# A change to a kernel

A Trainium2 kernel in raw Bass. Each change is traced through the code before it is run; then its result is given, and at the end why.

## The inputs

From the reference program:

~~~python
D_MODEL = 1024
BATCH = 1
SEQ = 512
DEPTH = 1
MOBA_HEADS = 8
MOBA_HEAD_DIM = 64
MOBA_BLOCK = 256
MOBA_TOPK = 3
MOBA_Q_CHUNK = 16
MOBA_WIDTH = MOBA_HEADS * MOBA_HEAD_DIM
DIFF_HEADS = 4
DIFF_HEAD_DIM = 64
DIFF_Q_BLOCK = 128
DIFF_WIDTH = DIFF_HEADS * 2 * DIFF_HEAD_DIM
N_BRANCHES = 2
IN_COLS = 3 * MOBA_WIDTH + 3 * DIFF_WIDTH + N_BRANCHES * D_MODEL
D_FF = -(-8 * D_MODEL // (3 * 256)) * 256
NORM_EPS = 1e-6
SUBLN_EPS = 1e-5
ALIBI_MAX_BIAS = 8.0
NEG = -1e30
GLA_HEADS = 4
GLA_DK = 64
GLA_DV = 128
GLA_GATE_RANK = 16
GLA_GATE_TAU = 16.0
GLA_CHUNK = 64
GLA_QK = GLA_HEADS * GLA_DK
GLA_V = GLA_HEADS * GLA_DV
ATTN_HEADS = 8
ATTN_HEAD_DIM = 64
ATTN_DIM = ATTN_HEADS * ATTN_HEAD_DIM
DILATED_PAIRS = ((128, 1), (512, 4), (2048, 16))
ATTN_BLOCK = 128
MIX_WIDTH = GLA_V + ATTN_DIM
IN_SPLITS = (GLA_QK, GLA_QK, GLA_V, GLA_V, GLA_GATE_RANK, ATTN_DIM, ATTN_DIM, ATTN_DIM)
IN_WIDTH = sum(IN_SPLITS)
D_FF_2 = 2816
CONV_WIDTH = 3
N_MOD = 6
EPS = 1e-6
def setup_inputs(seed=0):
    out = dict(first_inputs(seed))
    for name, value in second_inputs(seed + 1).items():
        if name != "x":
            out[name + "_2"] = value
    return out
def setup_inputs(seed=0):
    import zlib
    import numpy as np
    out = dict(_drawn_inputs(seed))
    spreads = {}
    factors = {'lam_q1': 29.962,
     'b_ada_2': 3.995,
     'norm1_g_2': 8.0,
     'gla_w_gate_2': 2.951,
     'gla_b_gate_2': 40.913,
     'gla_norm_g_2': 8.0,
     'q_norm_g_2': 8.0,
     'k_norm_g_2': 8.0,
     'norm2_g_2': 8.0,
     'conv_b_2': 8.0}
    for name, (base, spread) in spreads.items():
        noise = np.random.default_rng([zlib.crc32(name.encode()), seed]).standard_normal(out[name].shape)
        drawn = base * np.exp(spread * noise) if base else spread * noise
        out[name] = __import__('jax').numpy.asarray(drawn.astype(out[name].dtype))
    for name, factor in factors.items():
        out[name] = (out[name] * factor).astype(out[name].dtype)
    return out
~~~

## The kernel

This version passes the check below. Parts that the changes do not touch are left out, as marked.

~~~python
from contextlib import ExitStack, contextmanager
import numpy as np
import concourse.bass as bass
from concourse import mybir
F32 = mybir.dt.float32
F32R = mybir.dt.float32r
I32 = mybir.dt.int32
ACT = mybir.ActivationFunctionType
ALU = mybir.AluOpType
P = 128
S = 512
NT = S // P
D = 1024
KD = D // P
FF = 2816
NF = FF // P
SLOTS = 3
KU = 8
# ... lines 19 to 34 left out
def slopes_table():
    moba, diff = slopes_first()
    dil = [2.0 ** (-(h + 1)) for h in range(8)]
    return [float(v) for v in moba] + [float(v) for v in np.repeat(diff, 2)] + dil
VEC_COLS = [("norm_mix_pre_g", 8), ("norm_mix_post_g", 8), ("norm_ffn_pre_g", 8), ("norm_ffn_post_g", 8),
            ("norm1_g_2", 8), ("norm2_g_2", 8), ("b_ada_2", 48), ("gla_b_gate_2", 2), ("diff_subln_g", 1),
            ("gla_norm_g_2", 1), ("c_2", 8), ("conv_b_2", 44), ("conv_w_2", 132), ("q_norm_g_2", 1), ("k_norm_g_2", 1)]
VEC_AT = {}
VECS = 0
# ... lines 44 to 53 stand in the diff
    def next(self, signal, ahead=0, times=1):
        unit, credit = signals[signal.name]
        key = (signal.name, ahead)
        self.n[key] = self.n.get(key, 0) + times
        value = self.n[key] - ahead + credit
        if self.loop is None:
            assert value > 0, f"below 1: {key}"
            return value * unit
        i, per, start = self.loop
        assert key in per, f"not in the loop: {key}"
        assert start[key] + times - ahead + credit > 0, f"starts below 1: {key}"
        return i * (per[key] * unit) + value * unit
    def skip(self, signal, times, ahead=0):
# ... lines 67 to 72 left out
    def repeat(self, times, counts):
        per = {((k[0].name, k[1]) if isinstance(k, tuple) else (k.name, 0)): v for k, v in counts.items()}
        start = {k: self.n.get(k, 0) for k in per}
        with self.eng.Fori(0, times) as i:
            self.loop = (i, per, start)
            yield i
            self.loop = None
        bad = {k: self.n.get(k, 0) - start[k] for k in per
               if self.n.get(k, 0) - start[k] != per[k]}
        assert not bad, f"waits in one iteration: {bad}"
        for k in per:
            self.n[k] = start[k] + per[k] * times
signals = {}
def build(nc, a, out):
    with ExitStack() as ctx:
# ... lines 88 to 100 left out
        def signal(name, unit=1, credit=0):
            sem = ctx.enter_context(nc.semaphore(name))
            signals[sem.name] = (unit, credit)
            return sem
# ... lines 105 to 114 left out
        modc = sb("modc", [48])
# ... lines 116 to 128 left out
        xT = sb("xT", [KD, S])
# ... lines 130 to 133 left out
        h_hi = sb("h_hi", [KD, S], F32R)
        h_lo = sb("h_lo", [KD, S], F32R)
        (oT,), _ = region(h_at, ("oT", [KD, S], F32))
        tmp_at = base[0]
        hbuf = sb("hbuf", [2, S])
        sq = sb("sq", [2, S])
        sqacc = sb("sqacc", [S])
        rstd = sb("rstd", [S])
        big_at = base[0]
        assert big_at + NF * S * 8 <= nc.sbuf_usable_end, (big_at, nc.sbuf_usable_end)
        (f_hi, f_lo), _ = region(big_at, ("f_hi", [NF, S], F32R), ("f_lo", [NF, S], F32R))
# ... lines 145 to 156 left out
        (sil, fbuf, cval, cgate), _ = region(tmp_at, ("sil", [S], F32), ("fbuf", [S], F32), ("cval", [S], F32),
                                             ("cgate", [S], F32))
# ... lines 159 to 176 left out
        bank = [ctx.enter_context(nc.psum_tensor(f"bank{i}", [P, S], F32)) for i in range(8)]
        G0, G1, S0, S1, T0, T1, O0, O1 = bank
        G, SB_, TB, OB = (G0, G1), (S0, S1), (T0, T1), (O0, O1)
# ... lines 180 to 185 left out
        split_ready = [signal(f"split_ready{s}", credit=1) for s in range(SLOTS)]
        unit_done = [signal(f"unit_done{s}", credit=1) for s in range(SLOTS)]
# ... lines 188 to 229 left out
        drained = [signal("drained0", credit=1), signal("drained1", credit=1)]
        drained_x = [signal("drained_x0", credit=1), signal("drained_x1", credit=1)]
        sq_g = [signal("sq_g0"), signal("sq_g1")]
        sq_used = [signal("sq_used0", credit=1), signal("sq_used1", credit=1)]
        silu_r = signal("silu_r", credit=1)
        gate_pre, gate_read, up_read = signal("gate_pre"), signal("gate_read", credit=1), signal("up_read", credit=1)
        x_sq_r = signal("x_sq_r")
        f_f32 = signal("f_f32", credit=1)
        f_hi_r = signal("f_hi_r")
# ... lines 239 to 245 stand in the diff
        z_copied = signal("z_copied")
        z_ln = signal("z_ln")
        gv_staged = signal("gv_staged")
# ... lines 249 to 267 left out
        def col(name, k=0):
            return cols[:, bass.ds(k + VEC_AT[name], 1)]
        block = ctx.enter_context(nc.Block())
        @block.gpsimd
        def _(pool):
            w = Waits(pool)
            step = signal("pool_step")
            def then(ins):
                ins.then_inc(step, 1)
                pool.wait_ge(step, w.next(step))
# ... lines 278 to 292 left out
            def ada_chunk(c, last=False):
                pool.wait_ge(ada_mm, w.next(ada_mm, ahead=1))
# ... lines 295 to 320 left out
        def _(sp):
            w = Waits(sp)
            def load(slot, src, k0=0, k1=KU):
                sp.wait_ge(split_ready[slot], w.next(split_ready[slot], ahead=1))
                sp.dma_start(raw[:, slot, k0:k1, :], src.rearrange("p (k c) -> p k c", c=P)).then_inc(raw_in[slot], 16)
            def tile(name, t, k0=0, k1=KU):
                return a[name][bass.ds(t, 1), :, k0 * P:k1 * P].rearrange("t p n -> (t p) n")
            sp.dma_start(cols[:, :], a["cols"]).then_inc(vec_in, 16)
            sp.dma_start(lamv[:, :, :], a["lam"]).then_inc(vec_in, 16)
            for k in range(0, KD, 2):
                sp.dma_start(xT[:, k:k + 2, :], a["x"][:, k:k + 2, :]).then_inc(x_in[k // 2], 16)
            per3 = {(split_ready[s], 1): 1 for s in range(3)}
# ... lines 333 to 335 left out
            per3 = {(split_ready[s], 1): 1 for s in range(3)}
# ... lines 337 to 342 left out
            def gate_round(c):
                load(0, tile("w_in", 24 + c))
                load(1, tile("w_in", 32 + c))
                load(2, tile("w_branch", c))
            gate_round(0)
            with w.repeat(7, per3) as c:
                gate_round(c + 1)
            def two_tiles(name):
# ... lines 351 to 385 stand in the diff
                sp.wait_ge(drained_x[k % 2], w.next(drained_x[k % 2]))
                sp.dma_start(out[:, k, :], xT[:, k, :]).then_inc(stored, 16)
            sp.wait_ge(stored, 16 * KD)
        @block.tensor
        def _(pe):
            w = Waits(pe)
            for free in (v_turned, ada_mm, *unit_done):
                pe.sem_inc(free, 1)
            def products(to, slot, hi, lo, k0=0, k1=KU, rhs0=0, K=KU, first=0, fresh=False, late=None):
                if k0 == 0:
                    pe.wait_ge(split_ready[slot], w.next(split_ready[slot]))
                for k in range(k0, k1):
                    if fresh:
                        pe.wait_ge(h_ready, w.next(h_ready))
                    if late and k == k1 - 1:
                        pe.wait_ge(late, w.next(late))
                    for n, (wt, act_) in enumerate(((w_hi, hi), (w_hi, lo), (w_lo, hi))):
                        last = pe.matmul(to[:, :], wt[:, slot, k, :], act_[:, rhs0 + k, :],
                                         start=(k == first and n == 0), stop=(k == K - 1 and n == 2))
                return last
            def unit(to, slot, hi, lo, k0=0, k1=KU, **kw):
                last = products(to, slot, hi, lo, k0, k1, **kw)
                if k1 == KU:
                    last.then_inc(unit_done[slot], 1)
            def sum_squares():
                w.skip(sq_g[0], 4)
                w.skip(sq_used[1], 4)
                pe.wait_ge(sq_used[0], w.next(sq_used[0], times=4))
                pe.matmul(S0[:, :], ones[:, :], sqacc[:, :], start=True, stop=False)
                pe.wait_ge(sq_g[1], w.next(sq_g[1], times=4))
                pe.matmul(S0[:, :], ones[:, :], sq[:, 1, :], start=False, stop=True).then_inc(ms_ready, 1)
            def sum_squares_by_tile():
                for k in range(KD):
                    pe.wait_ge(sq_g[k % 2], w.next(sq_g[k % 2]))
                    pe.matmul(S0[:, :], ones[:, :], sq[:, k % 2, :], start=(k == 0),
                              stop=(k == KD - 1)).then_inc(sq_used[k % 2] if k < KD - 1 else ms_ready, 1)
                for g in range(2):
                    w.skip(sq_used[g], 4)
            def two_units(to, slots, squares=False):
                for slot in slots:
                    pe.wait_ge(split_ready[slot], w.next(split_ready[slot]))
                for k in range(KU):
                    pe.wait_ge(h_ready, w.next(h_ready))
                    for g, slot in enumerate(slots):
                        for n, (wt, act_) in enumerate(((w_hi, h_hi), (w_hi, h_lo), (w_lo, h_hi))):
                            last = pe.matmul(to[g][:, :], wt[:, slot, k, :], act_[:, k, :],
                                             start=(k == 0 and n == 0), stop=(k == KU - 1 and n == 2))
                        if k == KU - 1:
                            last.then_inc(unit_done[slot], 1)
                    if squares:
                        pe.wait_ge(x_sq_r, w.next(x_sq_r))
                        last = pe.matmul(S0[:, :], ones[:, :], x_sq[:, k, :], start=(k == 0), stop=(k == KU - 1))
                        if k == KU - 1:
                            last.then_inc(ms_ready, 1)
# ... lines 440 to 459 left out
            def attention(kind, nxt):
# ... lines 461 to 516 left out
                if kind == "diff":
                    pe.wait_ge(y_f32, w.next(y_f32, ahead=1))
                pe.wait_ge(yt_tok, w.next(yt_tok, times=2))
# ... lines 520 to 539 left out
            pe.wait_ge(y_ready, w.next(y_ready, times=KD))
            def gates(first=False):
                pe.wait_ge(siga, w.next(siga, ahead=1))
                if first:
                    w.skip(sigb, 1, ahead=1)
                else:
                    unit(G0, 0, h_hi, h_lo)
                    pe.wait_ge(sigb, w.next(sigb, ahead=1))
                    unit(G1, 1, h_hi, h_lo)
                pe.wait_ge(m_f32, w.next(m_f32, ahead=1))
# ... lines 550 to 552 left out
            with w.repeat(7, {(siga, 1): 1, (sigb, 1): 1, (m_f32, 1): 1,
                              **{split_ready[s]: 1 for s in range(3)}}):
                gates()
            def two_tiles(hi, lo, read, times, late=None):
                def pair(late=None):
                    for s in range(2):
                        pe.wait_ge(read[s], w.next(read[s], ahead=1))
                        unit(G[s], s, hi, lo, late=None if s else late)
                if late:
                    pair(late)
# ... lines 563 to 582 stand in the diff
                    pair()
            pe.wait_ge(m_ready, w.next(m_ready, times=KD - 1))
            pe.wait_ge(siga, w.next(siga, times=8))
            pe.wait_ge(sigb, w.next(sigb, times=8))
            two_tiles(m_hi, m_lo, drained, 3, late=m_ready)
            sum_squares()
            ffn(gate_read, up_read, True)
# ... lines 590 to 596 stand in the diff
                last = pe.matmul(TB[t][:, :], wgate[0:16, P * t:P * t + P], glr[0:16, :], start=True, stop=True)
            last.then_inc(z_done, 1)
            head_bank = (S0, S1, O0, O1)
# ... lines 600 to 606 stand in the diff
                    if h == 0:
                        pe.wait_ge(z_copied, w.next(z_copied, times=2))
                    if h >= 2:
# ... lines 610 to 626 left out
            pe.wait_ge(g_evac, w.next(g_evac, times=2))
            w.skip(k_staged, 8)
            project(0, 3, "dil")
            pe.wait_ge(gv_evac, w.next(gv_evac, times=2))
            pe.wait_ge(lev_read, w.next(lev_read, times=4))
# ... lines 632 to 637 left out
            pe.wait_ge(kb_evac, w.next(kb_evac, times=2))
# ... lines 639 to 686 left out
        def _(act):
# ... lines 688 to 690 left out
            def then(ins):
                ins.then_inc(act_step, 1)
                act.wait_ge(act_step, w.next(act_step))
            def split_hi(s, K=KU):
                act.wait_ge(raw_in[s], w.next(raw_in[s]))
                act.wait_ge(unit_done[s], w.next(unit_done[s], ahead=1))
                act.activation(w_hi[:, s, 0:K, :], raw[:, s, 0:K, :], ACT.Copy).then_inc(hi_ready[s], 1)
# ... lines 698 to 763 left out
            def attention(kind, nxt, i, tile):
# ... lines 765 to 790 left out
                act.activation(y_hi[:, bass.ds(tile, 1), :].rearrange("p a s -> p (a s)"), yf[:, :], ACT.Copy).then_inc(y_hi_r, 1)
# ... lines 792 to 806 left out
            def gates(c, last=False):
                act.wait_ge(unit_done[0], w.next(unit_done[0]))
                act.activation(sig[:, 0, :], G0[:, :], ACT.Sigmoid).then_inc(siga, 1)
                split_hi(0)
                act.wait_ge(unit_done[1], w.next(unit_done[1]))
                act.activation(sig[:, 1, :], G1[:, :], ACT.Sigmoid).then_inc(sigb, 1)
                split_hi(1)
                if not last:
                    split_hi(2)
                act.wait_ge(m_f32, w.next(m_f32))
                act.activation(m_hi[:, bass.ds(c, 1), :].rearrange("p a s -> p (a s)"), mbuf[:, :], ACT.Copy).then_inc(m_hi_r, 1)
            act.preload_act_table_set("sigmoid_and_others")
            with w.repeat(7, {unit_done[0]: 1, unit_done[1]: 1, m_f32: 1,
                              **{raw_in[s]: 1 for s in range(3)}, **{(unit_done[s], 1): 1 for s in range(3)}}) as c:
                gates(c)
# ... lines 822 to 840 stand in the diff
                    square(k, xT[:, k, :])
            inverse_rms()
            for k in range(KD):
# ... lines 844 to 899 stand in the diff
                    act.activation(gq[:, n, :], src, ACT.Copy, scale=0.125).then_inc(g_evac, 1)
                elif n < 4:
                    act.activation(gk[:, n - 2, :], src, ACT.Copy).then_inc(g_evac, 1)
                elif n < 8:
                    if n >= 5:
                        act.wait_ge(gv_turned, w.next(gv_turned))
                    else:
                        act.wait_ge(b_ready, w.next(b_ready, times=2))
# ... lines 908 to 910 left out
                else:
                    act.activation(gres[:, n - 8, :], src, ACT.Copy).then_inc(g_evac, 1)
                split_hi(s)
                if n == 0:
                    act.wait_ge(z_done, w.next(z_done))
                    for t in range(2):
                        z, l = zs[t]
                        act.activation(z[:, :], TB[t][:, :], ACT.Identity, bias=col("gla_b_gate_2", t)).then_inc(z_copied, 1)
                    act.wait_ge(z_copied, w.next(z_copied, times=2))
# ... lines 920 to 928 left out
            act.wait_ge(g_evac, w.next(g_evac, times=13))
            act.activation(gres[:, :, :], gres[:, :, :], ACT.Silu).then_inc(gres_r, 1)
            act.preload_act_table_set("natural_log_exp_and_others")
            def chunk_hi(c):
                act.wait_ge(gy_f32, w.next(gy_f32))
                act.activation(y_hi[:, 0:4, P * c:P * c + P], gyf[:, :].rearrange("p (h q) -> p h q", q=P),
                               ACT.Copy).then_inc(gy_hi, 1)
# ... lines 936 to 950 left out
            split_hi(1)
            chunk_hi(NCH - 1)
            stage_v()
            split_hi(2)
            qk_inverse_rms(1)
            w.skip(t_done, 16)
            with w.repeat(3, {**common, **staging, t_done: 4, qk_ms: 2, act_step: 4}) as i:
                attention("dil", "dil", 0, i + 4)
# ... lines 959 to 990 stand in the diff
            w = Waits(dve)
            for free in (q_taken, k_taken, y_f32, m_f32, *sq_used, f_f32, conv_gd, conv_vd, *drained_x, ada_out, gate_read, up_read,
                         y_ready, m_ready, f_ready, *split_ready, gy_ready):
                dve.sem_inc(free, 1)
            for free in (s_read, yt_tok, h_ready, x_ready):
                dve.sem_inc(free, 2)
            dve.sem_inc(lev_read, 4)
            def then(ins):
                ins.then_inc(dve_step, 1)
                dve.wait_ge(dve_step, w.next(dve_step))
            def at_k(t, k):
                return t[:, bass.ds(k, 1), :].rearrange("p a s -> p (a s)")
            def split_lo(s, K=KU):
                dve.wait_ge(hi_ready[s], w.next(hi_ready[s]))
                dve.tensor_tensor(w_lo[:, s, 0:K, :], raw[:, s, 0:K, :], w_hi[:, s, 0:K, :].bitcast(F32),
                                  ALU.subtract).then_inc(split_ready[s], 1)
# ... lines 1007 to 1010 left out
            def skip_last_square():
                w.skip(sq_g[1], 1)
                w.skip(sq_used[1], 1)
            def add_squares(k):
                dve.wait_ge(sq_g[k % 2], w.next(sq_g[k % 2]))
                dve.tensor_tensor(sqacc[:, :], sqacc[:, :], sq[:, k % 2, :], ALU.add).then_inc(sq_used[k % 2], 1)
                dve.wait_ge(sq_used[k % 2], w.next(sq_used[k % 2]))
            def norm_apply(gain):
                dve.wait_ge(rstd_ready, w.next(rstd_ready))
                def lo(k):
                    dve.wait_ge(n_hi, w.next(n_hi))
                    dve.tensor_tensor(h_lo[:, k, :], hbuf[:, k % 2, :], h_hi[:, k, :].bitcast(F32),
                                      ALU.subtract).then_inc(h_ready, 1)
                for k in range(KD):
                    dve.wait_ge(h_ready, w.next(h_ready, ahead=2))
                    ins = dve.scalar_tensor_tensor(out=hbuf[:, k % 2, :], in0=xT[:, k, :], scalar=gain(k),
                                                   in1=rstd[:, :], op0=ALU.mult, op1=ALU.mult)
                    ins.then_inc(n_f32, 1)
# ... lines 1029 to 1031 left out
            def modulated_lo():
                dve.wait_ge(rstd_ready, w.next(rstd_ready))
                def lo(k):
                    dve.wait_ge(n_hi, w.next(n_hi))
                    dve.tensor_tensor(h_lo[:, k, :], hbuf[:, k % 2, :], h_hi[:, k, :].bitcast(F32),
                                      ALU.subtract).then_inc(h_ready, 1)
                for k in range(KD):
                    dve.wait_ge(h_ready, w.next(h_ready, ahead=2))
                    dve.tensor_tensor(hbuf[:, k % 2, :], xT[:, k, :], rstd[:, :], ALU.mult).then_inc(xr_ready, 1)
                    if k >= 1:
                        lo(k - 1)
                lo(KD - 1)
            def clear_sum():
                then(dve.memset(sqacc[:, :], 0.0))
            def post_norm(gain, then_scaled=None):
                dve.wait_ge(rstd_ready, w.next(rstd_ready))
                def lo(k):
                    dve.wait_ge(n_hi, w.next(n_hi))
                    dve.scalar_tensor_tensor(out=h_lo[:, k, :], in0=xT[:, k, :], scalar=then_scaled(k),
                                             in1=h_hi[:, k, :].bitcast(F32), op0=ALU.mult, op1=ALU.subtract).then_inc(h_ready, 1)
                def scaled(k):
                    dve.wait_ge(x_ready, w.next(x_ready, ahead=2))
                    dve.scalar_tensor_tensor(out=hbuf[:, k % 2, :], in0=oT[:, k, :], scalar=gain(k),
                                             in1=rstd[:, :], op0=ALU.mult, op1=ALU.mult).then_inc(dve_step, 1)
                scaled(0)
                for k in range(KD):
                    if k < KD - 1:
                        scaled(k + 1)
                    dve.wait_ge(dve_step, w.next(dve_step))
                    dve.tensor_tensor(xT[:, k, :], xT[:, k, :], hbuf[:, k % 2, :], ALU.add).then_inc(x_ready, 1)
                    if then_scaled and k >= 1:
                        lo(k - 1)
                if then_scaled:
                    lo(KD - 1)
                    w.skip(h_ready, KD, ahead=2)
                else:
                    skip_squares()
# ... lines 1069 to 1120 left out
            def attention(kind, nxt, rnd, tile):
# ... lines 1122 to 1171 left out
                dve.wait_ge(y_ready, w.next(y_ready, ahead=1))
                if kind == "diff":
                    ins = dve.tensor_scalar(yf[:, :], T1[:, :], subg[:, :], None, ALU.mult)
                else:
                    ins = dve.tensor_copy(yf[:, :], T1[:, :])
                ins.then_inc(y_f32, 1)
# ... lines 1178 to 1181 left out
                dve.tensor_tensor(at_k(y_lo, tile), yf[:, :], at_k(y_hi, tile).bitcast(F32), ALU.subtract).then_inc(y_ready, 1)
# ... lines 1183 to 1193 left out
            def gates(c, last=False):
# ... lines 1195 to 1199 left out
                dve.wait_ge(m_ready, w.next(m_ready, ahead=1))
# ... lines 1201 to 1207 left out
                dve.tensor_tensor(at_k(m_lo, c), mbuf[:, :], at_k(m_hi, c).bitcast(F32), ALU.subtract).then_inc(m_ready, 1)
            with w.repeat(7, {**staging, siga: 1, sigb: 1, unit_done[2]: 1, dve_step: 2, m_f32: 1, (m_ready, 1): 1, m_hi_r: 1,
                              }) as c:
                gates(c)
            gates(7, last=True)
            dve.wait_ge(ada_out, w.next(ada_out, times=8))
            for n, name in enumerate(("norm1_g_2", "norm2_g_2")):
                then(dve.tensor_scalar(mod_a[:, n, :], modc[:, 24 * n + 8:24 * n + 16], 1.0, None, ALU.add))
                then(dve.tensor_tensor(mod_a[:, n, :], mod_a[:, n, :], cols[:, VEC_AT[name]:VEC_AT[name] + 8], ALU.mult))
# ... lines 1217 to 1222 stand in the diff
                    split_lo(g)
# ... lines 1224 to 1286 stand in the diff
                dve.wait_ge(z_ln, w.next(z_ln))
                then(dve.scalar_tensor_tensor(out=l[:, :], in0=z[:, :], scalar=0.0, in1=l[:, :], op0=ALU.min, op1=ALU.subtract))
                for c in range(NCH):
# ... lines 1290 to 1292 left out
            dve.wait_ge(b_ready, w.next(b_ready, times=2))
# ... lines 1294 to 1306 left out
            def level_arg(n):
                e = lev[:, n % 2, :, :]
                if n == 8:
                    b4 = gb[:, :, :].rearrange("p t (c s) -> p (t c) s", s=P)
                    dve.tensor_tensor(e.rearrange("p t (c s) -> p (t c) s", s=P), b4[:, :, P - 1:P].broadcast_to([P, 2 * NCH, P]),
                                      b4, ALU.subtract).then_inc(lev_arg, 1)
# ... lines 1313 to 1317 left out
                dve.tensor_tensor(e1, b1, ref, ALU.subtract).then_inc(lev_arg, 1)
# ... lines 1319 to 1330 left out
            def level_pick(n):
                for h in range(4):
                    dve.wait_ge(lev_read, w.next(lev_read, ahead=4))
                    dve.wait_ge(lev_done, w.next(lev_done))
                    dve.copy_predicated(gacc[:, h, :].rearrange("p (c s) -> p c s", s=P),
                                        masks[:, n:n + 1, :].broadcast_to([P, NCH, P]),
                                        (S0, S1, O0, O1)[h][:, :].rearrange("p (c s) -> p c s", s=P)).then_inc(lev_read, 1)
# ... lines 1338 to 1344 stand in the diff
                    dve.wait_ge(gv_turned, w.next(gv_turned))
                    dve.tensor_copy(gvt[:, :, P * h:P * h + P], TB[h % 2][:, :].rearrange("p (c s) -> p c s", s=P)).then_inc(gv_evac, 1)
                level_pick(n - 4)
                level_mul(n - 3)
            split_lo(1)
            split_lo(2)
# ... lines 1351 to 1354 left out
            dve.wait_ge(dec_exp, w.next(dec_exp, times=2))
# ... lines 1356 to 1360 left out
            def chunk_lo(c):
                dve.wait_ge(gy_hi, w.next(gy_hi))
                dve.tensor_tensor(y_lo[:, 0:4, P * c:P * c + P], gyf[:, :].rearrange("p (h q) -> p h q", q=P),
                                  y_hi[:, 0:4, P * c:P * c + P].bitcast(F32), ALU.subtract).then_inc(gy_ready, 1)
            def chunk_gate(c):
                dve.wait_ge(gy_done, w.next(gy_done))
                dve.wait_ge(gy_ready, w.next(gy_ready, ahead=1))
# ... lines 1368 to 1371 left out
            for c in range(NCH):
# ... lines 1373 to 1385 left out
                for h in range(4):
                    last = dve.tensor_scalar(gon[:, P * h:P * h + P], OB[c % 2][:, P * h:P * h + P], grs[:, c % 2, h:h + 1],
# ... lines 1388 to 1390 left out
            for s in range(3):
                split_lo(s)
            w.skip(a_ready, 16)
            with w.repeat(3, {**common, **staging, a_ready: 8, qk_rs[0]: 1, qk_rs[1]: 1}) as i:
# ... lines 1395 to 1408 stand in the diff
                    split_lo(g)
                    add_squares(g)
            update(0, 6)
# ... lines 1412 to 1419 stand in the diff
                                              in1=to[:, 2:S], op0=ALU.mult, op1=ALU.add))
# ... lines 1421 to 1442 stand in the diff
def kernel(**inputs):
    import concourse.bacc as bacc
    from concourse.bass_utils import run_bass_kernel_spmd
    x = {k: np.asarray(v) for k, v in inputs.items()}
    arrays = {name: column_tiles(x[name][0]) for name in
              ("w_in", "w_out", "w_gate", "w_up", "w_down", "w_out_2", "w_up_2", "w_down_2")}
# ... lines 1449 to 1451 left out
    arrays["w_in_2"] = column_tiles(np.concatenate([w2[:, 0:1536], w2[:, 1536:1664], w2[:, 1552:3088]], axis=1))
# ... lines 1453 to 1474 left out
~~~

## The check

Each version is built for the chip and then run in the instruction-level simulator with its race detector on. The run must end, and the outputs must be finite and agree with the reference within bounds. A version can fail by a data race, a semaphore race, a deadlock, NaN or inf, wrong values, a read of memory that it has not written, or a refusal by the build. The simulator fills memory that was never written with NaN and refuses most reads of bytes that still belong to an earlier tile.

## Change 1, to the kernel above

~~~diff
--- before.py
+++ after.py
@@ -44,10 +44,13 @@
 for _name, _cols in VEC_COLS:
     VEC_AT[_name] = VECS
     VECS += _cols
-PHASES = [("attention", 8, 8, 8), ("gates", 8, 8, 8), ("w_out", 4, 4, 0), ("ffn", NF, NF, 0), ("down", 8, 8, 8),
-          ("gla", 4, 4, 5), ("dilated", 4, 4, 4), ("w_out_2", 4, 4, 0), ("ffn_2", NF, NF, 0), ("down_2", 8, 8, 8)]
+PHASES = [("attention", 8, 8, 8), ("gates", 8, 8, 8), ("w_out", 4, 4, 0), ("ffn", NF, NF - 1, 1), ("down", 8, 8, 8),
+          ("gla", 4, 5, 4), ("dilated", 4, 4, 4), ("w_out_2", 4, 4, 0), ("ffn_2", NF, NF - 1, 1), ("down_2", 8, 8, 8)]
 UNITS_BEFORE = {name: [sum(p[1 + s] for p in PHASES[:n]) for s in range(SLOTS)]
                 for n, (name, *_) in enumerate(PHASES)}
+DOWN = (1, 0, 2)
+def gla_slot(n):
+    return -n % SLOTS
 class Waits:
     def __init__(self, eng):
         self.eng, self.n, self.loop = eng, {}, None
@@ -239,7 +242,7 @@
         f_ready = signal("f_ready", credit=1)
         conv_g, conv_v = signal("conv_g"), signal("conv_v")
         conv_gd, conv_vd = signal("conv_gd", credit=1), signal("conv_vd", credit=1)
-        conv_first = signal("conv_first")
+        conv_first, conv_up = signal("conv_first"), signal("conv_up")
         wg_in = signal("wg_in", 16)
         g_evac = signal("g_evac")
         z_done = signal("z_done")
@@ -351,35 +354,40 @@
                 with w.repeat(4, {(split_ready[0], 1): 1, (split_ready[1], 1): 1}) as c:
                     for s in range(2):
                         load(s, tile(name, c * 2 + s))
-            def ffn_rounds(gate, up, up0):
-                with w.repeat(NF, {(split_ready[0], 1): 1, (split_ready[1], 1): 1}) as j:
-                    load(0, tile(gate, j))
-                    load(1, tile(up, up0 + j))
             def down_unit(name, c, s):
                 k0, k1 = s * KU, min(NF, s * KU + KU)
                 load(s, tile(name, c, k0, k1), 0, k1 - k0)
-            def down_rounds(name, first=0):
-                with w.repeat(KD - first, per3) as c:
-                    for s in range(3):
-                        down_unit(name, c + first, s)
+            def ffn_rounds(gate, up, up0, down):
+                load(0, tile(gate, 0))
+                load(1, tile(up, up0 + 1))
+                down_unit(down, 0, 2)
+                with w.repeat(NF - 2, {(split_ready[0], 1): 1, (split_ready[1], 1): 1}) as j:
+                    load(0, tile(gate, j + 1))
+                    load(1, tile(up, j + (up0 + 2)))
+                load(0, tile(gate, NF - 1))
+            def down_rounds(name):
+                down_unit(name, 0, 1)
+                down_unit(name, 0, 0)
+                for c in range(1, KD):
+                    for s in DOWN:
+                        down_unit(name, c, s)
+            load(2, tile("w_up", 0))
             two_tiles("w_out")
-            ffn_rounds("w_gate", "w_up", 0)
+            ffn_rounds("w_gate", "w_up", 0, "w_down")
             down_rounds("w_down")
-            load(2, tile("w_in_2", 12))
+            load(1, tile("w_in_2", 12))
             load(0, tile("w_in_2", 0))
-            load(1, tile("w_in_2", 1))
+            load(2, tile("w_in_2", 1))
             sp.wait_ge(m2_free, w.next(m2_free))
             sp.dma_start(wgate[0:16, :], a["gla_w_gate"]).then_inc(wg_in, 16)
             for n in range(2, 12):
-                load(n % 3, tile("w_in_2", n))
+                load(gla_slot(n), tile("w_in_2", n))
             with w.repeat(4, per3) as i:
                 qkv_round("w_in_2", 13, i)
-            down_unit("w_down_2", 0, 2)
+            load(2, tile("w_up_2", NF))
             two_tiles("w_out_2")
-            ffn_rounds("w_up_2", "w_up_2", NF)
-            down_unit("w_down_2", 0, 0)
-            down_unit("w_down_2", 0, 1)
-            down_rounds("w_down_2", 1)
+            ffn_rounds("w_up_2", "w_up_2", NF, "w_down_2")
+            down_rounds("w_down_2")
             for g in range(2):
                 w.skip(drained_x[g], 4)
             for k in range(KD):
@@ -563,20 +571,20 @@
                 with w.repeat(times, {**{split_ready[s]: 1 for s in range(2)}, (read[0], 1): 1, (read[1], 1): 1}):
                     pair()
             def ffn(read0, read1, squares):
-                two_units((T0, T1), (0, 1), squares)
+                two_units((T0, T1), (0, 2), squares)
                 with w.repeat(NF - 1, {**{split_ready[s]: 1 for s in range(2)}, (read0, 1): 1, (read1, 1): 1}):
+                    pe.wait_ge(read1, w.next(read1, ahead=1))
+                    unit(G1, 1, h_hi, h_lo)
                     pe.wait_ge(read0, w.next(read0, ahead=1))
                     unit(G0, 0, h_hi, h_lo)
-                    pe.wait_ge(read1, w.next(read1, ahead=1))
-                    unit(G1, 1, h_hi, h_lo)
             def down(read):
                 pe.wait_ge(f_ready, w.next(f_ready, times=NF - 1))
                 def pair(late=None):
                     for g in range(2):
                         pe.wait_ge(read[g], w.next(read[g], ahead=1))
-                        unit(G[g], 0, f_hi, f_lo, K=NF)
-                        unit(G[g], 1, f_hi, f_lo, rhs0=8, K=NF, first=-1)
-                        products(G[g], 2, f_hi, f_lo, 0, 6, rhs0=16, K=6, first=-1,
+                        unit(OB[g], 1, f_hi, f_lo, rhs0=8, K=NF)
+                        unit(OB[g], 0, f_hi, f_lo, K=NF, first=-1)
+                        products(OB[g], 2, f_hi, f_lo, 0, 6, rhs0=16, K=6, first=-1,
                                  late=None if g else late).then_inc(unit_done[2], 1)
                 pair(f_ready)
                 with w.repeat(3, {**{split_ready[s]: 2 for s in range(3)}, (read[0], 1): 1, (read[1], 1): 1}):
@@ -590,7 +598,7 @@
             down(drained)
             sum_squares()
             sum_squares_by_tile()
-            two_units((S1, G1), (2, 0))
+            two_units((S1, G1), (1, 0))
             pe.wait_ge(g_evac, w.next(g_evac))
             pe.wait_ge(wg_in, w.next(wg_in))
             for t in range(2):
@@ -600,7 +608,7 @@
             for n in range(1, 12):
                 if n >= 2:
                     pe.wait_ge(g_evac, w.next(g_evac))
-                unit(G[(n + 1) % 2], n % 3, h_hi, h_lo)
+                unit(G[(n + 1) % 2], gla_slot(n), h_hi, h_lo)
                 if n >= 5 and n < 9:
                     h = n - 5
                     pe.wait_ge(gv_staged, w.next(gv_staged))
@@ -822,19 +830,25 @@
             gates(7, last=True)
             act.preload_act_table_set("natural_log_exp_and_others")
             w.start(unit_done, "w_out")
-            def out_tile(g, c):
+            def out_tile(g, c, banks=G):
                 act.wait_ge(sq_used[g], w.next(sq_used[g], ahead=1))
-                act.activation(sq[:, g, :], G[g][:, :], ACT.Square).then_inc(sq_g[g], 1)
-                act.activation(oT[:, bass.ds(c, 1), :].rearrange("p a s -> p (a s)"), G[g][:, :], ACT.Copy).then_inc(drained[g], 1)
+                act.activation(sq[:, g, :], banks[g][:, :], ACT.Square).then_inc(sq_g[g], 1)
+                act.activation(oT[:, bass.ds(c, 1), :].rearrange("p a s -> p (a s)"), banks[g][:, :], ACT.Copy).then_inc(drained[g], 1)
             def x_tile(g, c):
                 act.wait_ge(drained_x[g], w.next(drained_x[g]))
                 square(g, xT[:, bass.ds(c, 1), :].rearrange("p a s -> p (a s)"))
             two = {**{raw_in[s]: 1 for s in range(2)}, **{(unit_done[s], 1): 1 for s in range(2)}}
-            with w.repeat(4, {**two, unit_done[0]: 1, unit_done[1]: 1, (sq_used[0], 1): 1, (sq_used[1], 1): 1}) as c:
+            split_hi(2)
+            with w.repeat(3, {**two, unit_done[0]: 1, unit_done[1]: 1, (sq_used[0], 1): 1, (sq_used[1], 1): 1}) as c:
                 for g in range(2):
                     act.wait_ge(unit_done[g], w.next(unit_done[g]))
                     out_tile(g, c * 2 + g)
                     split_hi(g)
+            act.wait_ge(unit_done[0], w.next(unit_done[0]))
+            out_tile(0, 6)
+            split_hi(0)
+            act.wait_ge(unit_done[1], w.next(unit_done[1]))
+            out_tile(1, 7)
             def new_x_squares():
                 for k in range(KD):
                     act.wait_ge(x_ready, w.next(x_ready))
@@ -844,56 +858,58 @@
                 act.wait_ge(x_ready, w.next(x_ready))
                 act.activation(h_hi[:, k, :], xT[:, k, :], ACT.Identity, scale=col("norm_ffn_pre_g", k)).then_inc(n_hi, 1)
                 act.activation(x_sq[:, k, :], xT[:, k, :], ACT.Square).then_inc(x_sq_r, 1)
+                if k == 3:
+                    split_hi(1)
             inverse_rms(buffered=False)
             act.preload_act_table_set("silu_and_others")
             def gated(j, gate):
+                if gate is gate_read:
+                    split_hi(1)
                 split_hi(0)
                 act.wait_ge(gate, w.next(gate))
                 act.activation(sil[:, :], cgate[:, :], ACT.Silu).then_inc(silu_r, 1)
-                split_hi(1)
                 act.wait_ge(f_f32, w.next(f_f32))
                 act.activation(f_hi[:, bass.ds(j, 1), :].rearrange("p a s -> p (a s)"), fbuf[:, :], ACT.Copy).then_inc(f_hi_r, 1)
             gated(0, gate_pre)
             with w.repeat(NF - 1, {**two, gate_read: 1, f_f32: 1}) as j:
                 gated(j + 1, gate_read)
             w.start(unit_done, "down")
-            def down(each, last_splits):
+            def down(each):
                 split_hi(2, K=6)
                 per = {**{raw_in[s]: 2 for s in range(3)}, **{(unit_done[s], 1): 2 for s in range(3)}, unit_done[2]: 2,
                        (sq_used[0], 1): 1, (sq_used[1], 1): 1}
                 with w.repeat(3, per) as c:
                     for g in range(2):
-                        for s in range(3):
+                        for s in DOWN:
                             if s == 2:
                                 act.wait_ge(unit_done[2], w.next(unit_done[2]))
                                 each(g, c * 2 + g)
                             split_hi(s, K=(6 if s == 2 else KU))
                 for g in range(2):
-                    for s in range(3):
+                    for s in DOWN:
                         if s == 2:
                             act.wait_ge(unit_done[2], w.next(unit_done[2]))
                             each(g, 6 + g)
-                        if g == 0:
+                        if s < 2 or g == 0:
                             split_hi(s, K=(6 if s == 2 else KU))
-                for s in last_splits:
-                    split_hi(s)
             act.preload_act_table_set("natural_log_exp_and_others")
-            down(out_tile, (2, 0, 1))
+            down(lambda g, c: out_tile(g, c, OB))
             inverse_rms()
+            split_hi(2)
             new_x_squares()
             inverse_rms()
             modulated_hi(lambda k: mod_a[:, 0, k:k + 1], lambda k: modc[:, k:k + 1])
             w.start(unit_done, "gla")
-            act.wait_ge(unit_done[2], w.next(unit_done[2]))
+            act.wait_ge(unit_done[1], w.next(unit_done[1]))
             act.activation(glr[0:16, :], S1[0:16, :], ACT.Copy).then_inc(g_evac, 1)
-            split_hi(2)
+            split_hi(1)
             zs = ((gz, gl), (gvs, gyf))
             def level_exp(n):
                 act.wait_ge(lev_arg, w.next(lev_arg))
                 e = lev[:, n % 2, :, :]
                 act.activation(e, e, ACT.Exp, scale=1.0 / GLA_TAU).then_inc(lev_exp, 1)
             for n in range(12):
-                s = n % 3
+                s = gla_slot(n)
                 act.wait_ge(unit_done[s], w.next(unit_done[s]))
                 src = G[(n + 1) % 2][:, :]
                 if n < 2:
@@ -959,32 +975,38 @@
             attention("dil", None, 0, 7)
             w.start(unit_done, "ffn_2")
             two_x = {**two, (sq_used[0], 1): 1, (sq_used[1], 1): 1, drained_x[0]: 1, drained_x[1]: 1}
-            with w.repeat(4, two_x) as c:
+            with w.repeat(3, two_x) as c:
                 for g in range(2):
                     split_hi(g)
                     x_tile(g, c * 2 + g)
+            split_hi(0)
+            x_tile(0, 6)
+            x_tile(1, 7)
             inverse_rms()
+            split_hi(1)
             modulated_hi(lambda k: mod_a[:, 1, k:k + 1], lambda k: modc[:, 24 + k:25 + k])
             def conv_tap(t, bank_, to, ready):
                 act.activation(to[:, :], bank_[:, :], ACT.Identity, scale=col("conv_w_2", t + 88),
                                bias=col("conv_b_2", t)).then_inc(ready, 1)
             act.preload_act_table_set("silu_and_others")
-            def conv_round(j, gate, up, free):
+            def conv_round(j, gate, up, done, free):
+                act.wait_ge(unit_done[done], w.next(unit_done[done]))
+                conv_tap(j + NF, up, cval, conv_v)
+                if done == 1:
+                    split_hi(1)
                 act.wait_ge(unit_done[0], w.next(unit_done[0]))
                 conv_tap(j, gate, cgate, conv_g)
                 split_hi(0)
                 act.wait_ge(free, w.next(free))
                 act.activation(sil[:, :], cgate[:, :], ACT.Silu).then_inc(silu_r, 1)
-                act.wait_ge(unit_done[1], w.next(unit_done[1]))
-                conv_tap(j + NF, up, cval, conv_v)
-                split_hi(1)
                 act.wait_ge(f_f32, w.next(f_f32))
                 act.activation(f_hi[:, bass.ds(j, 1), :].rearrange("p a s -> p (a s)"), fbuf[:, :], ACT.Copy).then_inc(f_hi_r, 1)
-            conv_round(0, T0, T1, conv_first)
+            conv_round(0, T0, T1, 2, conv_first)
             with w.repeat(NF - 1, {**two, unit_done[0]: 1, unit_done[1]: 1, conv_gd: 1, f_f32: 1}) as j:
-                conv_round(j + 1, G0, G1, conv_gd)
+                conv_round(j + 1, G0, G1, 1, conv_gd)
+            split_hi(2, K=6)
             with w.repeat(7, {**{raw_in[s]: 1 for s in range(3)}, **{(unit_done[s], 1): 1 for s in range(3)}}) as c:
-                for s in range(3):
+                for s in DOWN:
                     split_hi(s, K=(6 if s == 2 else KU))
         @block.vector
         def _(dve):
@@ -1217,6 +1239,7 @@
             two = {hi_ready[0]: 1, hi_ready[1]: 1}
             sums = {sq_g[0]: 1, sq_g[1]: 1, sq_used[0]: 1, sq_used[1]: 1}
             clear_sum()
+            split_lo(2)
             with w.repeat(3, {**two, **sums}):
                 for g in range(2):
                     add_squares(g)
@@ -1224,63 +1247,61 @@
             add_squares(0)
             skip_last_square()
             split_lo(0)
+            post_norm(lambda k: col("norm_mix_post_g", k), lambda k: col("norm_ffn_pre_g", k))
             split_lo(1)
-            post_norm(lambda k: col("norm_mix_post_g", k), lambda k: col("norm_ffn_pre_g", k))
             w.start(unit_done, "ffn")
             dve.wait_ge(rstd_ready, w.next(rstd_ready))
-            def gated(j, gate, up, first=False):
-                dve.wait_ge(unit_done[0], w.next(unit_done[0]))
-                if first:
-                    dve.tensor_tensor(cgate[:, :], gate[:, :], rstd[:, :], ALU.mult).then_inc(gate_pre, 1)
-                else:
-                    dve.tensor_tensor(cgate[:, :], gate[:, :], rstd[:, :], ALU.mult).then_inc(gate_read, 1)
-                split_lo(0)
-                dve.wait_ge(unit_done[1], w.next(unit_done[1]))
-                ins = dve.tensor_tensor(cval[:, :], up[:, :], rstd[:, :], ALU.mult)
-                if first:
-                    then(ins)
-                else:
-                    ins.then_inc(up_read, 1)
-                    dve.wait_ge(up_read, w.next(up_read))
-                dve.wait_ge(silu_r, w.next(silu_r))
-                dve.wait_ge(f_ready, w.next(f_ready, ahead=1))
+            def finish_f(j):
                 dve.tensor_tensor(fbuf[:, :], cval[:, :], sil[:, :], ALU.mult).then_inc(f_f32, 1)
-                split_lo(1)
                 dve.wait_ge(f_f32, w.next(f_f32))
                 dve.wait_ge(f_hi_r, w.next(f_hi_r))
                 dve.tensor_tensor(at_k(f_lo, j), fbuf[:, :], at_k(f_hi, j).bitcast(F32), ALU.subtract).then_inc(f_ready, 1)
-            gated(0, T0, T1, first=True)
+            dve.wait_ge(unit_done[0], w.next(unit_done[0]))
+            dve.tensor_tensor(cgate[:, :], T0[:, :], rstd[:, :], ALU.mult).then_inc(gate_pre, 1)
+            dve.wait_ge(unit_done[2], w.next(unit_done[2]))
+            then(dve.tensor_tensor(cval[:, :], T1[:, :], rstd[:, :], ALU.mult))
+            split_lo(0)
+            dve.wait_ge(silu_r, w.next(silu_r))
+            dve.wait_ge(f_ready, w.next(f_ready, ahead=1))
+            finish_f(0)
             with w.repeat(NF - 1, {**two, silu_r: 1, unit_done[0]: 1, unit_done[1]: 1, up_read: 1, f_f32: 1,
                                    f_hi_r: 1, (f_ready, 1): 1}) as j:
-                gated(j + 1, G0, G1)
-            def down(each, more, last=None):
+                dve.wait_ge(unit_done[1], w.next(unit_done[1]))
+                dve.tensor_tensor(cval[:, :], G1[:, :], rstd[:, :], ALU.mult).then_inc(up_read, 1)
+                split_lo(1)
+                dve.wait_ge(unit_done[0], w.next(unit_done[0]))
+                dve.tensor_tensor(cgate[:, :], G0[:, :], rstd[:, :], ALU.mult).then_inc(gate_read, 1)
+                split_lo(0)
+                dve.wait_ge(up_read, w.next(up_read))
+                dve.wait_ge(silu_r, w.next(silu_r))
+                dve.wait_ge(f_ready, w.next(f_ready, ahead=1))
+                finish_f(j + 1)
+            def down(each, more, last=None, follows=False):
                 per = {**{hi_ready[s]: 2 for s in range(3)}, **more}
                 with w.repeat(3, per) as c:
                     for g in range(2):
-                        for s in range(3):
+                        for s in DOWN:
                             if s == 2:
                                 each(g, c * 2 + g)
                             split_lo(s, K=(6 if s == 2 else KU))
                 for g in range(2):
-                    for s in range(3):
+                    for s in DOWN:
                         if s == 2:
                             if g and last:
                                 last()
                             else:
                                 each(g, 6 + g)
-                        if g == 0:
+                        if g == 0 or follows and s < 2:
                             split_lo(s, K=(6 if s == 2 else KU))
             clear_sum()
             split_lo(2, K=6)
-            down(lambda g, c: add_squares(g), sums, skip_last_square)
-            for s in (2, 0, 1):
-                split_lo(s)
+            down(lambda g, c: add_squares(g), sums, skip_last_square, follows=True)
             post_norm(lambda k: col("norm_ffn_post_g", k))
+            split_lo(2)
             dve.memset(gacc[:, :, :], 0.0).then_inc(m2_free, 1)
             modulated_lo()
-            split_lo(2)
-            split_lo(0)
-            split_lo(1)
+            for n in (2, 3, 4):
+                split_lo(gla_slot(n))
             zs = ((gz, gl), (gvs, gyf))
             for t in range(2):
                 z, l = zs[t]
@@ -1338,7 +1359,7 @@
             dve.wait_ge(g_evac, w.next(g_evac, times=5))
             dve.sem_inc(lev_ready, 1)
             for n in range(4, 12):
-                split_lo((n + 1) % 3)
+                split_lo(gla_slot(n + 1))
                 level_arg(n - 3)
                 if 5 <= n < 9:
                     h = n - 5
@@ -1395,14 +1416,14 @@
                 attention("dil", "dil", i + 8, i + 4)
             clear_sum()
             attention("dil", None, 11, 7)
-            def add_to_x(mod, s):
+            def add_to_x(mod, s, banks):
                 def each(g, c):
                     dve.wait_ge(unit_done[g if s is None else s], w.next(unit_done[g if s is None else s]))
-                    dve.scalar_tensor_tensor(out=at_k(xT, c), in0=G[g][:, :], scalar=modc[:, bass.ds(c + mod, 1)],
+                    dve.scalar_tensor_tensor(out=at_k(xT, c), in0=banks[g][:, :], scalar=modc[:, bass.ds(c + mod, 1)],
                                              in1=at_k(xT, c), op0=ALU.mult, op1=ALU.add).then_inc(drained_x[g], 1)
                 return each
             w.start(unit_done, "w_out_2")
-            update = add_to_x(16, None)
+            update = add_to_x(16, None, G)
             with w.repeat(3, {**two, **sums, unit_done[0]: 1, unit_done[1]: 1}) as c:
                 for g in range(2):
                     update(g, c * 2 + g)
@@ -1412,8 +1433,8 @@
             split_lo(0)
             add_squares(0)
             update(1, 7)
+            modulated_lo()
             split_lo(1)
-            modulated_lo()
             def conv_taps(t, bank_, to, ready, done):
                 dve.wait_ge(ready, w.next(ready))
                 then(dve.scalar_tensor_tensor(out=to[:, 2:S], in0=bank_[:, 0:S - 2], scalar=col("conv_w_2", t),
@@ -1421,22 +1442,21 @@
                 dve.scalar_tensor_tensor(out=to[:, 1:S], in0=bank_[:, 0:S - 1], scalar=col("conv_w_2", t + 2 * NF),
                                          in1=to[:, 1:S], op0=ALU.mult, op1=ALU.add).then_inc(done, 1)
             def conv_gated(j, gate, up, free0, free1):
+                conv_taps(j + NF, up, cval, conv_v, free1)
+                if free1 is conv_vd:
+                    split_lo(1)
                 conv_taps(j, gate, cgate, conv_g, free0)
                 split_lo(0)
-                conv_taps(j + NF, up, cval, conv_v, free1)
                 dve.wait_ge(silu_r, w.next(silu_r))
-                dve.wait_ge(free1, w.next(free1, times=2 if free0 is free1 else 1))
+                dve.wait_ge(free1, w.next(free1))
                 dve.wait_ge(f_ready, w.next(f_ready, ahead=1))
-                dve.tensor_tensor(fbuf[:, :], cval[:, :], sil[:, :], ALU.mult).then_inc(f_f32, 1)
-                split_lo(1)
-                dve.wait_ge(f_f32, w.next(f_f32))
-                dve.wait_ge(f_hi_r, w.next(f_hi_r))
-                dve.tensor_tensor(at_k(f_lo, j), fbuf[:, :], at_k(f_hi, j).bitcast(F32), ALU.subtract).then_inc(f_ready, 1)
-            conv_gated(0, T0, T1, conv_first, conv_first)
+                finish_f(j)
+            conv_gated(0, T0, T1, conv_first, conv_up)
             with w.repeat(NF - 1, {**two, conv_g: 1, conv_v: 1, dve_step: 2, silu_r: 1, conv_vd: 1, f_f32: 1, f_hi_r: 1, (f_ready, 1): 1}) as j:
                 conv_gated(j + 1, G0, G1, conv_gd, conv_vd)
+            split_lo(2, K=6)
             w.start(unit_done, "down_2")
-            down(add_to_x(40, 2), {unit_done[2]: 2})
+            down(add_to_x(40, 2, OB), {unit_done[2]: 2})
 def column_tiles(m, width=P):
     k, n = m.shape
     return np.ascontiguousarray(m.reshape(k // P, P, n // width, width).transpose(2, 1, 0, 3).reshape(n // width, P, -1))
~~~

### Trace

1. Hunks in order.
 - `PHASES`: ffn (22,21,1), gla (4,5,4), same for the second layer; `DOWN`, `gla_slot` are new. New signal `conv_up`.
 - SP: `w_up` tile 0 goes to slot 2; loads reordered; gla slots become `-n % 3`.
 - PE: first ffn pair uses slots (0,2); the loop runs slot 1 then 0; down writes O0/O1, slots 1,0,2; `two_units((S1, G1), (1, 0))`.
 - ACT: `out_tile` takes banks; splits moved in w_out, ffn, down, gla, conv.
 - DVE: `finish_f`, ffn loop, down `follows`, gla split order, `add_to_x` banks, conv order.

2. Counts against `PHASES`. PE ffn: slot 0 gets 1+21=22 units, slot 1 gets 21, slot 2 gets 1. Gla: tile 12 in slot 1; n=0..11 gives slots 0,2,1,0,2,1,0,2,1,0,2,1, so totals 4,5,4. Down is 8,8,8. Before ffn_2 slot 2 has 8+8+0+1+8+4+4+0=33, and `conv_round(0, ..., 2, ...)` waits for the 34th unit, the one that fills T1. The constants agree.

3. Slot 2 around w_out. ACT `gates(7, last=True)` leaves slot 2 unsplit; SP's `load(2, tile("w_up", 0))`, ACT's `split_hi(2)` and DVE's `split_lo(2)` after `clear_sum` make one each. The ACT wait on `unit_done[2]` ahead=1 needs w_branch 7, whose product ACT has already passed through `m_f32`.
 ACT splits w_out tiles 2..7 in three trips, then gate 0; up 1 is split at `k == 3`. DVE: three trips, `split_lo(0)`, `post_norm`, `split_lo(1)`. Could `split_hi(1)` at k=3 starve `post_norm`? It needs raw up 1 (loaded right after gate 0) and w_out tile 7 finished; neither depends on `post_norm`.

4. First ffn, SP order: gate 0, up 1, down(0,2), then gate j+1, up j+2 for j=0..19, then gate 21, down(0,1), down(0,0). Down(0,2) waits for w_up 0's split, already made, so it does not block gate 1.
 ACT: `gated(0)` splits gate 1. Trip j splits slot 1 = up j+2, then slot 0 = gate j+2. Trip 0: up 2, gate 2. Trip 10: up 12, gate 12. Trip 20: down(0,1), down(0,0). DVE runs the same order. PE trip 0 takes up 1 into G1, then gate 1 into G0. SP's load of gate j+2 waits only for the split of gate j+1, done a trip earlier. No cycle.

5. ffn buffers. Could DVE overwrite `cval` while it is still read? `finish_f` waits `f_f32`, incremented by the multiply that reads `cval` and `sil`. `cgate` is rewritten after `silu_r` of the previous trip. ACT rewrites `sil` after `gate_read` j+1, issued after that `f_f32` wait. `fbuf` is protected by `f_hi_r` against ACT's read and by the `f_ready` ahead wait against DVE's own. For G1, PE waits `up_read` ahead=1: credit 1 in trip 0, then the prior read. In loop dictionaries, DVE uses up_read once, f_ready ahead once, and no `then`, matching the omission of dve_step. `cval`/`cgate` share bytes with `sq`: PE's square sum is finished before `rstd_ready`, and DVE waits for that.

6. Down accumulation. Slot 1 is called with first=0, so start falls on k=0,n=0. Slot 0 has `first=-1`, no start. Slot 2 stops at k=5. The late wait stands on f tile 21; tiles 0..20 are covered by `times=NF - 1`. Slot 1 reads f 8..15, slot 0 reads 0..7, slot 2 reads 16..21. The Trainium skill's PSUM page says the first matmul clears the bank's bits and later ones add; S0 is another bank, so nothing else disturbs the group.

7. O banks. Earlier users are attention heads, behind `y_ready times=KD` for the first layer. ACT's copy of tile 7 out of O1 is followed on ACT by the g_evac and z_copied work, and PE waits `g_evac` before the level banks. T0/T1/G readers finish before the late f_ready. The corresponding attention wait before w_out_2 is partly in omitted lines, but that output feeds w_out_2 itself.

8. Down splits, first layer. SP runs 1,0,2 per tile. ACT: slot 2 with K=6 first, six tiles in the loop, tile 7 at g=0, then slots 1,0 at g=1 for w_in_2 tiles 12 and 0; `split_hi(2)` after `inverse_rms` for tile 1. DVE with follows=True splits 1,0, then slot 2 after `post_norm`. SP reaches the `m2_free` wait only after loading tile 1; DVE needs tile 1 before the memset that signals it. The order closes.

9. Gla. ACT after glr splits slot 1 (tile 2), then 0,2,1,0,2,1,0,2 for tiles 3..10, slot 1 for 11 at n=8, then the next phase in slots 0,2,1. DVE: 1,0,2 for tiles 2,3,4, then `gla_slot(5..12)` = 1,0,2,1,0,2,1,0, then 1 and 2. Question: ACT ends 2 then 1, DVE 1 then 2. DVE waits on `hi_ready[1]` from ACT n=11, which needs tile 11, split by DVE at n=10, before the crossing. Separate semaphores per slot keep it legal. The last SP loads may come 0,1,2: slot 1's load waits for tile 11's split, also available without the next slot 2 split.

10. w_up_2 tile 22 takes the place of down_2(0,2) before w_out_2. It uses eight k tiles where the old load used six; the split of it is in the omitted attention body. `split_hi` and `split_lo` default to K=KU and `attention` takes no K argument; nothing printed shows a short split. The later down(0,2) gets its own new K=6 pair, followed by seven rounds, total eight.

11. Conv. ACT taps up into `cval` (T1 or G1), then gate into `cgate`. DVE follows in that order; first trip signals `conv_up`=1 and `conv_first`=1, each waited by its one reader. `finish_f` comes after the wait on `free1`, so the last `cval` tap has landed. Two `then` per trip match dve_step: 2. ACT's next `cval` write follows `f_f32`. ACT and DVE work at most on G0 and G1 separately; per-bank handoff is through conv_v/conv_g. In w_out_2, ACT splits gate 0 before x_tile(0,6) and up 1 after `inverse_rms`; DVE pairs them before and after `modulated_lo`.

12. Weighing: every reordered slot has equal loads, splits and units, and the waits have no cycle. The riskiest new access is the full-width use of slot 2 for w_up_2 tile 22; the default `K=KU` is the line supporting it. The forecast is a pass, with residual doubt in the omitted attention splits.

Verdict before the run: it passes the check (chance of passing: 85 in 100).

### Result

The version passed the check. It also gave the right result on a Trainium2 chip.

## Why change 1 passed

A near version failed with a data race:

~~~text
PsumBankConflict: PSUM bank conflict (core 0): DVE READ(bank0) and the earlier PE WRITE(bank0) both use PSUM bank 0, partitions 0-31, and nothing orders them: the earlier instruction is PE instruction #2837 and engine DVE is only synchronized with PE instructions through #2834.
Prior Instruction I-1749 :  PE Matmult out=[dt.float32@bank0_set:[[512, 128], [1, 512]]] in=[dt.float32r@f_hi_82_set+4096:[[11264, 128], [1, 512]], dt.float32r@w_lo_74_set+1024:[[3072, 128], [1, 128]]] start_tensor_calc=False stop_tensor_calc=False tile_size=(128, 128) tile_position=(0, 0) 
[cut]
~~~

From that version to this one (the hunks that bear on the fault; 2 others are left out):

~~~diff
--- before.py
+++ after.py
@@ -583,7 +583,7 @@
                     for g in range(2):
                         pe.wait_ge(read[g], w.next(read[g], ahead=1))
-                        unit(G[g], 1, f_hi, f_lo, rhs0=8, K=NF)
-                        unit(G[g], 0, f_hi, f_lo, K=NF, first=-1)
-                        products(G[g], 2, f_hi, f_lo, 0, 6, rhs0=16, K=6, first=-1,
+                        unit(OB[g], 1, f_hi, f_lo, rhs0=8, K=NF)
+                        unit(OB[g], 0, f_hi, f_lo, K=NF, first=-1)
+                        products(OB[g], 2, f_hi, f_lo, 0, 6, rhs0=16, K=6, first=-1,
                                  late=None if g else late).then_inc(unit_done[2], 1)
                 pair(f_ready)
@@ -831,8 +831,8 @@
             act.preload_act_table_set("natural_log_exp_and_others")
             w.start(unit_done, "w_out")
-            def out_tile(g, c):
+            def out_tile(g, c, banks=G):
                 act.wait_ge(sq_used[g], w.next(sq_used[g], ahead=1))
-                act.activation(sq[:, g, :], G[g][:, :], ACT.Square).then_inc(sq_g[g], 1)
-                act.activation(oT[:, bass.ds(c, 1), :].rearrange("p a s -> p (a s)"), G[g][:, :], ACT.Copy).then_inc(drained[g], 1)
+                act.activation(sq[:, g, :], banks[g][:, :], ACT.Square).then_inc(sq_g[g], 1)
+                act.activation(oT[:, bass.ds(c, 1), :].rearrange("p a s -> p (a s)"), banks[g][:, :], ACT.Copy).then_inc(drained[g], 1)
             def x_tile(g, c):
                 act.wait_ge(drained_x[g], w.next(drained_x[g]))
@@ -894,5 +894,5 @@
                             split_hi(s, K=(6 if s == 2 else KU))
             act.preload_act_table_set("natural_log_exp_and_others")
-            down(out_tile)
+            down(lambda g, c: out_tile(g, c, OB))
             inverse_rms()
             split_hi(2)
@@ -1418,13 +1417,12 @@
             clear_sum()
             attention("dil", None, 11, 7)
-            def add_to_x(mod, s):
+            def add_to_x(mod, s, banks):
                 def each(g, c):
                     dve.wait_ge(unit_done[g if s is None else s], w.next(unit_done[g if s is None else s]))
-                    dve.scalar_tensor_tensor(out=at_k(xT, c), in0=G[g][:, :], scalar=modc[:, bass.ds(c + mod, 1)],
+                    dve.scalar_tensor_tensor(out=at_k(xT, c), in0=banks[g][:, :], scalar=modc[:, bass.ds(c + mod, 1)],
                                              in1=at_k(xT, c), op0=ALU.mult, op1=ALU.add).then_inc(drained_x[g], 1)
                 return each
             w.start(unit_done, "w_out_2")
-            update = add_to_x(16, None)
-            split_lo(2)
+            update = add_to_x(16, None, G)
             with w.repeat(3, {**two, **sums, unit_done[0]: 1, unit_done[1]: 1}) as c:
                 for g in range(2):
@@ -1459,5 +1457,5 @@
             split_lo(2, K=6)
             w.start(unit_done, "down_2")
-            down(add_to_x(40, 2), {unit_done[2]: 2})
+            down(add_to_x(40, 2, OB), {unit_done[2]: 2})
 def column_tiles(m, width=P):
     k, n = m.shape
~~~

The easiest break is the handoff from the last ffn trip to `down`. `down` starts with slot 1, whose `split_ready[1]` comes from `split_lo(1)`. DVE issues that after reading G1 but before reading G0 for gate tile 21. The wait `f_ready, times=NF - 1` covers only f tiles 0..20, the `drained` wait (`ahead=1`) is already met by the last `w_out` drains, and the late `f_ready` stands at slot 2's last k. So no wait orders the last G0 read before `down`'s first products.

The near version wrote those products to `G[g]`. Its message shows this: a bank0 matmul with `w_lo` +1024 (slot 1, k=0) and `f_hi` +4096 (tile 8), that is the third product of `rhs0=8`. DVE was synchronized only through #2834, three instructions before #2837. The reader is likely `cgate` from `G0`; the message does not name it.

Here `unit(OB[g], 1, ...)` writes O0/O1, and `out_tile` and `add_to_x` read `OB`. The kernel before the change used G but began `down` with slot 0, whose `split_lo(0)` followed the G0 read. The rule is the Trainium skill's PSUM page, and the message's: two engines must be ordered per bank and quadrant.

The trace in hindsight. The forecast was right. Step 7 decided it: the O banks are handed over by `y_ready` and returned through `g_evac`. It did not ask why `down` left G. "T0/T1/G readers finish before the late f_ready" is true, but that wait comes after the first two units' products, too late for a G bank written by slot 1. Step 6 likewise had f tiles 0..20 and the late wait without drawing the consequence. Steps 7 and 10 rested partly on left-out attention lines; the pass settles both in the simulator, the O banks before the second `down` and the slot 2 split of `w_up_2` tile 22, and the chip run gave the right result.

To carry over. When a change reorders weight slots or bank reads, list for each PSUM bank the wait that orders its last read before the next phase's first matmul. A slot's split semaphore covers only the reads issued before that split.
